# A change to a kernel

A Trainium2 kernel in raw Bass. Each change is traced through the code before it is run; then its result is given, and at the end why.

## The inputs

From the reference program:

~~~python
D_MODEL = 1024
BATCH = 1
SEQ = 512
DEPTH = 1
DEC_BATCH = 8
DEC_SEQ = 1
PAST_LEN = 4096
PAGE_SIZE = 128
D_A = D_MODEL
D_B = D_MODEL
D_C = D_MODEL
K_A = 3
K_B = 31
CHUNK = 128
C_GROUPS = 8
C_HEAD = D_C // C_GROUPS
N_BRANCH = 3
SPLIT_WIDTHS = (D_A, D_A, D_A, D_B, D_B, D_C, D_C, N_BRANCH * D_MODEL)
D_IN_TOTAL = 3 * D_A + 2 * D_B + 2 * D_C + N_BRANCH * D_MODEL
N_EXPERTS = 16
N_EXPERT_GROUPS = 4
EXPERTS_PER_GROUP = N_EXPERTS // N_EXPERT_GROUPS
TOP_K = 2
D_EXPERT = D_MODEL // 2
ALPHA = (2 * DEPTH) ** 0.25
BETA = (8 * DEPTH) ** -0.25
LN_EPS = 1e-5
kernel_name = 'parallel_conv_chunkmlp_moe_decode_step'
_drawn_inputs = setup_inputs
def setup_inputs(seed: int = 0) -> dict:
    key = jax.random.key(seed)
    ks = iter(jax.random.split(key, 40))
    f32 = jnp.float32
    def nrm(shape, scale):
        return jax.random.normal(next(ks), shape, f32) * scale
    return {
        'x_prompt': nrm((BATCH, SEQ, D_MODEL), 1.0),
        'x_sample': nrm((DEC_BATCH, DEC_SEQ, D_MODEL), 1.0),
        'state_conv_a': nrm((DEPTH, DEC_BATCH, K_A - 1, D_A), 1.0),
        'state_conv_b': nrm((DEPTH, DEC_BATCH, K_B - 1, D_B), 1.0),
        'w_in': nrm((DEPTH, D_MODEL, D_IN_TOTAL), D_MODEL ** -0.5),
        'conv_a_w': nrm((DEPTH, K_A, D_A), K_A ** -0.5),
        'w_a_out': nrm((DEPTH, D_A, D_MODEL), BETA * D_A ** -0.5),
        'conv_b_w': nrm((DEPTH, K_B, D_B), K_B ** -0.5),
        'conv_b_bias': nrm((DEPTH, D_B), 0.02),
        'norm_b_g': 1.0 + nrm((DEPTH, D_B), 0.1),
        'norm_b_b': nrm((DEPTH, D_B), 0.02),
        'w_b_out': nrm((DEPTH, D_B, D_MODEL), BETA * D_B ** -0.5),
        'v_norm_g': 1.0 + nrm((DEPTH, D_C), 0.1),
        'v_norm_b': nrm((DEPTH, D_C), 0.02),
        'w_spatial': nrm((DEPTH, C_GROUPS, CHUNK, CHUNK), CHUNK ** -0.5),
        'b_spatial': 1.0 + nrm((DEPTH, C_GROUPS, CHUNK), 0.1),
        'w_c_out': nrm((DEPTH, D_C, D_MODEL), BETA * D_C ** -0.5),
        'w_o': nrm((DEPTH, D_MODEL, D_MODEL), BETA * D_MODEL ** -0.5),
        'ln1_g': 1.0 + nrm((DEPTH, D_MODEL), 0.1),
        'ln1_b': nrm((DEPTH, D_MODEL), 0.02),
        'router_w': nrm((D_MODEL, N_EXPERTS), D_MODEL ** -0.5),
        'router_b': nrm((N_EXPERTS,), 0.01),
        'expert_w_gate': nrm((DEPTH, N_EXPERTS, D_MODEL, D_EXPERT), D_MODEL ** -0.5),
        'expert_w_up': nrm((DEPTH, N_EXPERTS, D_MODEL, D_EXPERT), D_MODEL ** -0.5),
        'expert_w_down': nrm((DEPTH, N_EXPERTS, D_EXPERT, D_MODEL), BETA * D_EXPERT ** -0.5),
        'ln2_g': 1.0 + nrm((DEPTH, D_MODEL), 0.1),
        'ln2_b': nrm((DEPTH, D_MODEL), 0.02),
    }
def setup_inputs(seed=0):
    import zlib
    import numpy as np
    out = dict(_drawn_inputs(seed))
    spreads = {}
    factors = {'norm_b_b': 8.0, 'v_norm_b': 2.778, 'ln2_b': 2.816, 'conv_b_bias': 3.829}
    for name, (base, spread) in spreads.items():
        noise = np.random.default_rng([zlib.crc32(name.encode()), seed]).standard_normal(out[name].shape)
        drawn = base * np.exp(spread * noise) if base else spread * noise
        out[name] = __import__('jax').numpy.asarray(drawn.astype(out[name].dtype))
    for name, factor in factors.items():
        out[name] = (out[name] * factor).astype(out[name].dtype)
    return out
~~~

## The kernel

This version passes the check below. Parts that the changes do not touch are left out, as marked.

~~~python
from contextlib import ExitStack
import concourse.bass as bass
from concourse import mybir
F32 = mybir.dt.float32
F32R = mybir.dt.float32r
BF16 = mybir.dt.bfloat16
I32 = mybir.dt.int32
ALU = mybir.AluOpType
ACT = mybir.ActivationFunctionType
AX = mybir.AxisListType
P = 128
D = 1024
KB = D // P
TP, TS = 512, 8
T = TP + TS
HALF = T // 2
NTB = 5
KA, KC = 3, 31
E, EF = 16, 512
FB = EF // P
# ... lines 21 to 27 stand in the diff
EPS = 1e-5
A_BG, A_CG, A_H, B_VAL, B_GATE, C_U, C_V, G_A, G_B, G_C = (D * i for i in range(10))
# ... lines 30 to 48 left out
    def __init__(self, eng, sem, start=0):
        self.eng, self.sem, self.base, self.n, self.var = eng, sem, start, 0, None
# ... lines 51 to 56 left out
    def wait(self, lag=0):
        self.eng.wait_ge(self.sem, self.value(lag))
    def enter(self, i, per):
        self.outer, self.per, self.var, self.n0 = self.n, per, i * per, self.n
# ... lines 61 to 68 left out
def build(nc, x_prompt, x_sample, state_conv_a, state_conv_b, w_in, conv_a_w, w_a_out, conv_b_w, conv_b_bias,
# ... lines 70 to 82 left out
    with ExitStack() as ctx:
# ... lines 84 to 93 left out
        def place(name, where, shape, dt=F32, plus=0):
            return nc.alloc_sbuf_tensor_at(name, shape, dt, offset=at[where] + plus)
# ... lines 96 to 101 left out
        def sem(name):
            return ctx.enter_context(nc.semaphore(name))
# ... lines 104 to 110 left out
        vt = place("vt", "Q_HI", [P, 4, D])
        sq = place("sq", "Q_LO", [P, KB, T])
        sq_h = place("sq_h", "RING", [P, KB, T])
        tails = place("tails", "Q_LO", [38, 3, D])
        raw = place("raw", "RING", [P, 2, KB, P])
        w_hi = place("w_hi", "RING", [P, 2, KB, P], F32R, plus=2 * D * 4)
        w_lo = place("w_lo", "RING", [P, 2, KB, P], F32R, plus=4 * D * 4)
        x_tok = place("x_tok", "V", [P, 4, D])
        rows = place("rows", "M", [NROWS, D])
        xs_tok = place("xs_tok", "M", [TS, D], plus=D * 4)
        sb_tok = place("sb_tok", "M", [120, 2, D], plus=2 * D * 4)
        ws_nat = place("ws_nat", "CB", [P, KB, P])
        sb_t = place("sb_t", "Q_LO", [P, KB, TS, KC - 1])
        WB = KB * EF * 4
        slot_at = ("P_HI", "X_HI", "Q_HI")
        w_e = {"gate": [place(f"w_gate{i}", r, [P, D * FB]) for i, r in enumerate(slot_at)],
               "up": [place(f"w_up{i}", r, [P, D * FB], plus=WB) for i, r in enumerate(slot_at)],
# ... lines 128 to 136 stand in the diff
        h_back = place("h_back", "Q_HI", [P, NTB, D])
        ln2_rows = place("ln2_rows", "Q_HI", [P, 2, D], plus=NTB * D * 4)
        ev = [sb(f"ev{i}", [P, T]) for i in range(5)]
        b_pad = sb("b_pad", [P, KC - 1 + T])
        a_pad = sb("a_pad", [P, KA - 1 + T])
        acc_b = sb("acc_b", [P, T])
        acc_a = sb("acc_a", [P, T])
        par = sb("par", [P, KB * NROWS])
        bs = sb("bs", [P, KB, P])
        w00 = sb("w00", [P, KB])
        ws_t = sb("ws_t", [P, KB, P])
        ident = sb("ident", [P, P])
        mean_w = sb("mean_w", [P, P])
        tail_b = sb("tail_b", [P, KB, 38])
# ... lines 151 to 154 left out
        std = sb("std", [P, T])
        sums_b = acc_b
        sums = acc_a
# ... lines 158 to 162 left out
        id_cols = sb("id_cols", [P, NTB, 2], BF16)
        probs, oh1, oh2, t1, t2, posm = (place(f"router{i}", "b_pad", [P, NTB, E], plus=i * NTB * E * 4) for i in range(6))
        e_off, c4 = sb("e_off", [P, NTB, E]), sb("c4", [P, NTB, E])
        mb = sb("mb", [P, NTB, E], BF16)
        g_m1, g_m2, g_t, g_best = (sb(f"g{i}", [P, NTB, GROUPS]) for i in range(4))
        s_max, s_sum, s_w1, s_w2, s_ps, s_t, s_slot = (sb(f"s{i}", [P, NTB]) for i in range(7))
        slot_a, slot_b = sb("slot_a", [P, NTB], I32), sb("slot_b", [P, NTB], I32)
        ids = sb("ids", [C, 2], I32)
# ... lines 171 to 183 stand in the diff
        agg = sb("agg", [P, 2, 4])
        assert cursor[0] <= nc.sbuf_usable_end - 64, (cursor[0], nc.sbuf_usable_end)
        pr = [ctx.enter_context(nc.psum_tensor(f"pr{i}", [P, 2, 512], F32)) for i in range(2)]
        work = [ctx.enter_context(nc.psum_tensor(f"work{i}", [P, 2, 512], F32)) for i in range(2)]
# ... lines 188 to 224 left out
        y_in = [sem(f"y_in{b}") for b in range(NTB)]
# ... lines 226 to 228 left out
        MATRICES = ("gate", "up", "down")
        class Pass:
            def __init__(self, tag):
                self.onehot_ready, self.ids_mm, self.ids_ready = sem(tag + "onehot"), sem(tag + "ids_mm"), sem(tag + "ids_ready")
                self.gathered = sem(tag + "gathered")
                self.turned, self.hs_hi_ready, self.hs_lo_ready = sem(tag + "turned"), sem(tag + "hs_hi"), sem(tag + "hs_lo")
                self.landed = {k: [sem(tag + f"{k}_in{i}") for i in range(3)] for k in MATRICES}
                self.hi = {k: sem(tag + f"{k}_hi") for k in MATRICES}
# ... lines 237 to 244 stand in the diff
        READ = {"rows": (setup_done, 1), "xs": (x_split, KB + 1), "sb0": (setup_done, 2), "sb1": (setup_done, 3),
                "ws0": (setup_done, 4), "ws1": (setup_done, 5), "meanV": (centred, 1), "varV": (std_ready, 1),
# ... lines 247 to 250 left out
        READ.update({f"ht{b}": (h_tok_ready, b + 1) for b in range(NTB)})
# ... lines 252 to 256 left out
            return eng.value_load(count_i[0:1, 0:1], min_val=0, max_val=T)
        def each_tile(eng, step):
# ... lines 259 to 269 stand in the diff
            sp.dma_start(xs_tok[:], x_sample[:, 0, :]).then_inc(x_in, 16)
            def load(slot, n, view, col):
                sp.wait_ge(w_split, n * 2 + 2)
                sp.sem_inc(loads_begun, 1)
                sp.dma_start(raw[:, slot], view[:, :, bass.ds(col, P)]).then_inc(raw_in[slot], 16)
# ... lines 275 to 277 left out
            def pairs(n0, gate, out_v):
                with sp.Fori(0, KB) as o:
                    load(0, o * 2 + n0, in_v, o * P + gate)
# ... lines 281 to 291 left out
            views = {"gate": (gate_v, KB), "up": (up_v, KB), "down": (down_v, FB)}
            def expert_load(ps, s, e, kind):
# ... lines 294 to 314 stand in the diff
                    n = P if b < 4 else TS
                    sp.wait_ge(h_tok_ready, b + 1)
                    sp.dma_start(h_rows[b * P:b * P + n, :], h_tok[b][:]).then_inc(h_stored, 16)
            early = [(e, kind) for e in (0, 1) for kind in MATRICES][:4]
            for i in range(KB):
                load(i % 2, N_WO + i, o_v, i * P)
                if i % 2 and i // 2 < len(early):
                    e, kind = early[i // 2]
# ... lines 323 to 326 left out
                    expert_load(first, e, e, kind)
            expert_load(first, 1, 1, "up")
            sp.wait_ge(proj_done, 2 + N_END)
            expert_load(first, 2, 2, "gate")
            expert_load(first, 2, 2, "up")
            expert_load(first, 1, 1, "down")
            h_out()
            expert_load(first, 2, 2, "down")
            sp.sem_inc(first.stored, 16)
            expert_pass(first, 0, 0)
# ... lines 337 to 342 left out
            with sp.If(n_max > C):
                store(first, E - 1, E - 1, 0)
                sp.wait_ge(first.stored, 16 * (E + 1))
                sp.sem_inc(further.stored, 16)
# ... lines 347 to 352 left out
                sp.wait_ge(further.stored, 16 * (E * (PASSES - 1) + 1))
                load_back()
            with sp.Else():
                load_back()
                store(first, E - 1, E - 1, 0)
                sp.wait_ge(first.stored, 16 * (E + 1))
                sp.nop()
            sp.sem_inc(y_read, 1)
# ... lines 361 to 370 left out
        def _(pool):
            chain = Tally(pool, pool_chain)
            pool.sem_inc(w_split, 4)
# ... lines 374 to 383 left out
            def lower(slot, n):
                for h in range(2):
                    k = slice(h * KB // 2, (h + 1) * KB // 2)
                    pool.wait_ge(w_rounded, n * 2 + (h + 1))
                    pool.tensor_tensor(w_lo[:, slot, k], raw[:, slot, k], w_hi[:, slot, k].bitcast(F32), ALU.subtract).then_inc(w_split, 1)
# ... lines 389 to 396 left out
            pool.iota(id_cols[:, :, 0], pattern=[[P, NTB]], base=0, channel_multiplier=0, allow_small_or_imprecise_dtypes=True)
            pool.iota(id_cols[:, :, 1], pattern=[[0, NTB]], base=0, channel_multiplier=1, allow_small_or_imprecise_dtypes=True)
            pool.iota(e_off[:], pattern=[[0, NTB], [C, E]], base=0, channel_multiplier=0, allow_small_or_imprecise_dtypes=True)
            pool.iota(c4[:].rearrange("p b (g i) -> p (b g) i", i=PER_GROUP), pattern=[[0, NTB * GROUPS], [-1, PER_GROUP]],
# ... lines 401 to 407 left out
            def gather(ps, m, t):
                pool.wait_ge(ps.ids_ready, t + 2)
                pool.wait_ge(ps.turned, t + 1)
# ... lines 411 to 437 stand in the diff
            def finish(table):
                pool.wait_ge(y_read, 1)
                pool.wait_ge(slots_ready, 2)
                def fetch(b):
                    n = P if b < 4 else TS
                    for dst, slot in ((y_a, slot_a), (y_b, slot_b)):
                        pool.indirect_dma_start(out=dst[0:n, b, :], out_offset=None, in_=table,
                                                in_offset=bass.IndirectOffsetOnAxis(ap=slot[0:n, b:b + 1], axis=0)).then_inc(y_in[b], 16)
                for b in range(NTB):
                    fetch(b)
                for b in range(NTB):
# ... lines 449 to 452 left out
            with pool.If(n_max > C):
                with pool.Fori(0, PASSES - 1) as q:
                    expert_pass(further, q * E)
# ... lines 456 to 459 left out
        def _(act):
            act.sem_inc(evacuated, 2)
# ... lines 462 to 467 left out
            act.dma_start(bs[:], b_spatial[0].partition_broadcast(P)).then_inc(spatial_in, 16)
# ... lines 469 to 472 left out
            def round_w(slot, use, n):
                act.wait_ge(raw_in[slot], use * 16 + 16)
                act.wait_ge(proj_done, n + 1)
                for h in range(2):
                    k = slice(h * KB // 2, (h + 1) * KB // 2)
                    act.activation(w_hi[:, slot, k], raw[:, slot, k], ACT.Copy).then_inc(w_rounded, 1)
# ... lines 479 to 481 left out
            def halves(ap):
                return ap.rearrange("p (h t) -> p h t", h=2)
            for j in range(KB):
                act.wait_ge(x_turned, j + 1)
                act.activation(x_hi[:, j, 0:TP], pr[j // 2 % 2][:, j % 2, :], ACT.Copy).then_inc(x_rounded, 1)
            act.wait_ge(round_done, DONE["xs"])
            act.activation(x_hi[:, :, TP:T], work[TILE["xs"]][:, 0, 0:KB * TS].rearrange("p (k s) -> p k s", s=TS),
                           ACT.Copy).then_inc(x_rounded, 1)
# ... lines 490 to 516 left out
            def singles(n0, m0, count, last=False):
# ... lines 518 to 523 left out
                if last:
                    for s in range(2):
# ... lines 526 to 529 left out
                        evacuate(n, pr[s], halves(ev[2 * s][:]))
            def root(name, k):
# ... lines 532 to 534 left out
                act.activation(halves(std[:]), work[TILE[name]][:, :, 0:HALF], ACT.Sqrt, bias=eps_t[:, 0:1]).then_inc(std_ready, 1)
# ... lines 536 to 540 left out
            for c in range(4):
                act.wait_ge(round_done, DONE[f"vt{c}"])
                act.activation(vt[:, c, :].rearrange("p (h t) -> p h t", h=2), work[TILE[f"vt{c}"]][:], ACT.Copy).then_inc(vt_ready, 1)
            for i, (name, k) in enumerate((("tailB", 38), ("tailA", 10), ("tailV", 8))):
                act.wait_ge(round_done, DONE[name])
                act.activation(tails[0:k, i, :].rearrange("p (h t) -> p h t", h=2), work[TILE[name]][0:k], ACT.Copy).then_inc(tails_ready, 1)
# ... lines 547 to 551 left out
            act.dma_start(new_v_sample[0, :, 0, :], tails[0:8, 2, :]).then_inc(tails_out, 16)
            singles(N_U, 8, 8)
# ... lines 554 to 571 stand in the diff
                               bias=par[:, k * NROWS + R_L1B:k * NROWS + R_L1B + 1]).then_inc(h_ready, 1)
            act.wait_ge(lg_turned, 1)
            act.activation(lg[0:E, :].rearrange("p (h t) -> p h t", h=2), work[TILE["logits"]][0:E, :, 0:HALF], ACT.Copy).then_inc(lg_ready, 1)
            act.wait_ge(logits_ready, 1)
            act.activation(probs[:], probs[:], ACT.Exp).then_inc(exp_ready, 1)
            for b in range(NTB):
                n = P if b < 4 else TS
                act.wait_ge(round_done, DONE[f"ht{b}"])
# ... lines 580 to 625 stand in the diff
                act.nop()
            with act.Else():
                act.nop()
            for b in range(NTB):
# ... lines 630 to 637 left out
        def _(pe):
            pe.sem_inc(proj_done, 2)
            pe.wait_ge(const_ready, 1)
            pe.wait_ge(x_in, 32)
            for j in range(KB):
                if j >= 4:
                    pe.wait_ge(x_split, j - 3)
                for b in range(4):
                    mm = pe.transpose(pr[j // 2 % 2][:, j % 2, b * P:(b + 1) * P], x_tok[:, b, j * P:(j + 1) * P], ident[:])
                mm.then_inc(x_turned, 1)
            pe.wait_ge(rows_in, 160)
            for k in range(KB):
                mm = pe.transpose(work[1][:, 0, k * NROWS:(k + 1) * NROWS], rows[:, k * P:(k + 1) * P], ident[0:NROWS, 0:NROWS])
            mm.then_inc(round_done, 1)
            for k in range(KB):
                mm = pe.transpose(work[0][:, 0, k * TS:(k + 1) * TS], xs_tok[:, k * P:(k + 1) * P], ident[0:TS, 0:TS])
# ... lines 654 to 746 left out
            for k in range(KB):
                pe.wait_ge(h_ready, k + 1)
                for h in range(2):
                    mm = pe.matmul(work[TILE["logits"]][0:E, h, 0:HALF], rw[:, k, :], m[:, k, h * HALF:(h + 1) * HALF],
# ... lines 751 to 753 left out
            for b in range(NTB):
                n = P if b < 4 else TS
                mm = pe.transpose(work[TILE["logits"]][0:n, 0, b * E:(b + 1) * E], lg[0:E, b * P:b * P + n], ident[0:E, 0:E])
            mm.then_inc(round_done, 1)
            for b in range(NTB):
                n = P if b < 4 else TS
                work_wait(pe, f"ht{b}")
                for k in range(KB):
                    mm = pe.transpose(work[TILE[f"ht{b}"]][0:n, k // 4, k % 4 * P:(k % 4 + 1) * P], m[:, k, b * P:b * P + n], ident[:])
# ... lines 763 to 766 left out
            for b in range(NTB):
                mm = pe.matmul(work[0][:, 0, b * E:(b + 1) * E], tri[:], mb[:, b, :], start=True, stop=(b == 0))
                for c in range(b):
                    mm = pe.matmul(work[0][:, 0, b * E:(b + 1) * E], ones_b[:], mb[:, c, :], start=False, stop=(c == b - 1))
            for b in range(NTB):
                mm = pe.matmul(work[0][:, 0, NTB * E:(NTB + 1) * E], ones_b[:], mb[:, b, :], start=(b == 0), stop=(b == NTB - 1))
            mm.then_inc(round_done, 1)
            def find_ids(ps, t):
# ... lines 775 to 839 stand in the diff
                    pe.wait_ge(further.y_ready, q * E + (E + 1))
# ... lines 841 to 845 left out
        def _(dve):
            chain = Tally(dve, dve_chain)
            last = [chain]
            def do(ins, tally=chain):
                tally.inc(ins)
                last[0] = tally
            def settle():
                last[0].wait()
            gates = Tally(dve, gated, 3)
            dve.sem_inc(gated, 3)
# ... lines 856 to 865 left out
            do(dve.memset(b_pad[:, 0:KC - 1], 0.0))
# ... lines 867 to 936 left out
            def centre(name, z):
                dve.wait_ge(round_done, DONE[name])
                for h in range(2):
                    part = z[:, :, h * HALF:(h + 1) * HALF]
# ... lines 941 to 957 left out
            def merge(n0, o, b, how):
                dve.wait_ge(evacuated, o * 2 + (n0 + 1 + 3))
                gate, prod = ev[2 * b], ev[2 * b + 1]
# ... lines 961 to 1057 left out
            def step(ins, tally=chain):
                do(ins, tally)
                settle()
# ... lines 1061 to 1079 left out
            step(dve.scalar_tensor_tensor(probs[:], oh1[:], -2.0, probs[:], ALU.mult, ALU.add))
            first_of(grp(probs), flat(g_m2), grp(oh2), flat(g_t), PER_GROUP)
            step(dve.tensor_tensor(g_t[:], g_m1[:], g_m2[:], ALU.add))
# ... lines 1083 to 1086 left out
            do(dve.tensor_tensor(mb[:, 0:4, :], oh1[:, 0:4, :], oh2[:, 0:4, :], ALU.add))
            do(dve.tensor_tensor(mb[0:TS, 4, :], oh1[0:TS, 4, :], oh2[0:TS, 4, :], ALU.add), to_mb)
            do(dve.tensor_tensor(g_m1[:], g_m1[:], g_best[:], ALU.mult))
            step(dve.tensor_tensor(g_m2[:], g_m2[:], g_best[:], ALU.mult))
            do(dve.tensor_reduce(s_w1[:], g_m1[:], AX.X, ALU.add))
            step(dve.tensor_reduce(s_w2[:], g_m2[:], AX.X, ALU.add))
            step(dve.tensor_tensor(s_sum[:], s_w1[:], s_w2[:], ALU.add))
# ... lines 1094 to 1099 left out
            do(dve.tensor_copy(pos[:], work[0][:, 0, 0:NTB * E].rearrange("p (b e) -> p b e", e=E)))
            step(dve.tensor_reduce(s_ps[:, 0:1], work[0][:, 0, NTB * E:(NTB + 1) * E], AX.X, ALU.max))
            do(dve.tensor_copy(count_i[:], s_ps[:, 0:1]), to_count)
            step(dve.tensor_tensor(posm[:], pos[:], mb[:], ALU.mult))
            step(dve.scalar_tensor_tensor(posm[:], mb[:], -1.0, posm[:], ALU.add, ALU.add))
            def mark(ps, e):
                dve.tensor_tensor(onehot[:], rep(iota, 1, NTB), posm[:, :, bass.ds(e, 1)].to_broadcast([P, NTB, C]),
                                  ALU.is_equal).then_inc(ps.onehot_ready, 1)
# ... lines 1108 to 1162 stand in the diff
                do(dve.tensor_tensor(t2[:], oh[:], e_off[:], ALU.mult))
                do(dve.tensor_tensor(probs[:], oh[:], pos[:], ALU.mult))
                settle()
                do(dve.tensor_reduce(s_slot[:], t2[:], AX.X, ALU.add))
                step(dve.tensor_reduce(s_ps[:], probs[:], AX.X, ALU.add))
                step(dve.tensor_tensor(s_slot[:], s_slot[:], s_ps[:], ALU.add))
                for k in range(1, PASSES):
                    step(dve.tensor_scalar(s_t[:], s_ps[:], float(k * C), float(E * C - C), ALU.is_ge, ALU.mult))
                    step(dve.tensor_tensor(s_slot[:], s_slot[:], s_t[:], ALU.add))
                step(dve.tensor_copy(out[:], s_slot[:]), to_slots)
# ... lines 1173 to 1179 stand in the diff
                    dve.wait_ge(more_posm, q + 1)
                    expert_pass(further, q * E)
# ... lines 1182 to 1185 left out
            def combine(b):
# ... lines 1187 to 1191 left out
                step(dve.scalar_tensor_tensor(a, a, s_w1[0:n, b:b + 1], h_back[0:n, b, :], ALU.mult, ALU.add))
                step(dve.scalar_tensor_tensor(a, y_b[0:n, b, :], s_w2[0:n, b:b + 1], a, ALU.mult, ALU.add))
# ... lines 1194 to 1200 left out
            def shift(b):
                n, s = P if b < 4 else TS, b % 2
                dve.wait_ge(fin_g, b + 1)
                do(dve.tensor_tensor(fin[0:n, b, :], fin[0:n, b, :], ln2_rows[0:n, 1, :], ALU.add), to_fin)
            last[0] = chain
# ... lines 1206 to 1230 left out
~~~

## The check

Each version is built for the chip and then run in the instruction-level simulator with its race detector on. The run must end, and the outputs must be finite and agree with the reference within bounds. A version can fail by a data race, a semaphore race, a deadlock, NaN or inf, wrong values, a read of memory that it has not written, or a refusal by the build. The simulator fills memory that was never written with NaN and refuses most reads of bytes that still belong to an earlier tile.

## Change 1, to the kernel above

~~~diff
--- before.py
+++ after.py
@@ -21,7 +21,9 @@
 GROUPS, PER_GROUP = 4, 4
 CH = 4
 CW = D * FB // CH
-BY_POOL = {"gate": (1, 3), "up": (1,), "down": (1,)}
+BY_POOL = {"gate": (1, 3), "up": (1, 3), "down": (1,)}
+RING_AT = {"gate": (0, 1, 2, 3), "up": (4, 5, 0, 1), "down": (2, 3, 4, 5), "last": (0, 1, 2, 3)}
+N_RING = 6
 C = 96
 PASSES = -(-T // C)
 ALPHA = 2.0 ** 0.25
@@ -128,9 +130,7 @@
                "down": [place(f"w_down{i}", r, [P, D * FB], plus=2 * WB) for i, r in enumerate(slot_at)]}
         w_e_lo = {kind: [place(f"w_{kind}_lo{i}", r, [P, D * FB], F32R, plus=j * WB) for i, r in enumerate(slot_at)]
                   for j, kind in enumerate(("gate", "up", "down"))}
-        ring = place("ring", "RING", [P, CH, CW], F32R)
-        hs = place("hs", "RING", [C, D], plus=4 * D * 4)
-        y_out = place("y_out", "RING", [C, D], plus=5 * D * 4)
+        ring = place("ring", "RING", [P, N_RING, CW], F32R)
         y_a = place("y_a", "X_HI", [P, NTB, D])
         y_b = place("y_b", "X_HI", [P, NTB, D], plus=NTB * D * 4)
         fin = place("fin", "Q_HI", [P, NTB, D], plus=(NTB + 2) * D * 4)
@@ -171,13 +171,14 @@
         count_i = sb("count_i", [P, 1], I32)
         h_tok = [place("h_tok0", "RING", [P, D], plus=4 * D * 4), place("h_tok1", "RING", [P, D], plus=5 * D * 4),
                  place("h_tok2", "bs", [P, D]), place("h_tok3", "ws_t", [P, D]), place("h_tok4", "ev0", [TS, D])]
-        hs_hi = place("hs_hi", "ev0", [P, 2, KB, C], F32R)
-        hs_lo = place("hs_lo", "bs", [P, 2, KB, C], F32R)
-        silu = place("silu", "ev3", [C, EF])
-        u = place("u", "acc_b", [C, EF])
+        hs_x = [place("hs_x0", "ev0", [P, KB, 2, C], F32R), place("hs_x1", "bs", [P, KB, 2, C], F32R)]
+        hs = place("hs", "tail_b", [C, D])
+        silu = place("silu", "ev3", [P, FB, C])
         u_hi = place("u_hi", "ev4", [P, FB, C], F32R, plus=C * 4)
-        u_lo = place("u_lo", "acc_a", [P, FB, C], F32R)
-        onehot = place("onehot", "std", [P, NTB, C], BF16)
+        y_out = place("y_out", "b_pad", [C, D], plus=6 * NTB * E * 4)
+        u = place("u", "b_pad", [P, FB, C], plus=6 * NTB * E * 4 + D * 4)
+        u_lo = place("u_lo", "b_pad", [P, FB, C], F32R, plus=6 * NTB * E * 4 + D * 4 + FB * C * 4)
+        onehot = place("onehot", "b_pad", [P, NTB, C], BF16, plus=6 * NTB * E * 4 + D * 4 + 2 * FB * C * 4)
         iota = ev[4][:, 0:C]
         lg = ev[3]
         stats = sb("stats", [P, 2, 2, 6])
@@ -237,8 +238,8 @@
                 self.lo_dve = {k: sem(tag + f"{k}_lo_dve") for k in MATRICES}
                 self.lo_pool = {k: sem(tag + f"{k}_lo_pool") for k in MATRICES}
                 self.done = {k: sem(tag + f"{k}_done") for k in MATRICES}
-                self.silu_ready, self.u_ready, self.y_ready = sem(tag + "silu"), sem(tag + "u"), sem(tag + "y_ready")
-                self.u_turned, self.u_hi_ready, self.u_lo_ready = sem(tag + "u_turned"), sem(tag + "u_hi"), sem(tag + "u_lo")
+                self.gate_summed, self.silu_ready, self.up_summed = sem(tag + "gate_summed"), sem(tag + "silu"), sem(tag + "up_summed")
+                self.u_ready, self.u_hi_ready, self.u_lo_ready, self.y_ready = sem(tag + "u"), sem(tag + "u_hi"), sem(tag + "u_lo"), sem(tag + "y_ready")
                 self.stored = sem(tag + "stored")
         first, further = Pass("first_"), Pass("more_")
         block = ctx.enter_context(nc.Block())
@@ -259,11 +260,28 @@
             step(0, 0, 0)
             with eng.Fori(0, 2) as i:
                 for m in range(1, 7):
-                    step(i * 6 + m, m, i * 2 + m // 3)
+                    step(i * 6 + m, m, i * 2)
             for e in (13, 14, 15):
-                step(e, e, e // 3)
+                step(e, e, 0)
         def chunk(kind, slot, i, of=w_e):
-            return of[kind][slot][:, i * CW:(i + 1) * CW]
+            whole = of[kind][slot][:]
+            if kind == "down":
+                return whole[:, i * CW:(i + 1) * CW].rearrange("p (k f) -> p k f", f=P)
+            return whole.rearrange("p (k f) -> p k f", f=EF)[:, :, i * P:(i + 1) * P]
+        def rounded(kind, i, last=False):
+            return ring[:, RING_AT["last" if last else kind][i]].rearrange("p (k f) -> p k f", f=P)
+        def halves_of(t):
+            return t[:, :, 0:4 * C].rearrange("p b (j h t) -> p b j t h", j=2, h=2)
+        def by_bank(t):
+            return t[:].rearrange("p (b j) t -> p b j t", b=2)
+        def before_chunk(ps, kind, i, t, last=False):
+            if last:
+                return (ps.done["up"], t * CH + CH) if i < 2 else (ps.done["down"], t * CH + i - 1)
+            if kind == "gate":
+                return (ps.done["up"], (t - 1) * CH + i + 3) if i < 2 else (ps.done["down"], (t - 1) * CH + i - 1)
+            if kind == "up":
+                return (ps.done["down"], (t - 1) * CH + i + 3) if i < 2 else (ps.done["gate"], t * CH + i - 1)
+            return (ps.done["gate"], (t + 1) * CH + i + 3) if i < 2 else (ps.done["up"], (t + 1) * CH + i - 1)
         @block.sync
         def _(sp):
             sp.dma_start(x_tok[:], x_prompt[0].rearrange("(b p) n -> p b n", p=P)).then_inc(x_in, 16)
@@ -294,21 +312,20 @@
                 view, k = views[kind]
                 sp.dma_start(w_e[kind][s][:].rearrange("p (k n) -> p k n", k=k), view[:, bass.ds(e * k, k), :]).then_inc(ps.landed[kind][s], 16)
             def reload(ps, s, e, kind, t):
-                sp.wait_ge(ps.done[kind], t * CH + CH)
+                sp.wait_ge(ps.done[kind], t * CH + (2 * CH if kind == "down" else CH))
                 expert_load(ps, s, e + 3, kind)
             def store(ps, e, t, row0):
                 sp.wait_ge(ps.y_ready, t + 2)
                 sp.dma_start(y_rows[bass.ds(e * C + row0, C), :], y_out[:]).then_inc(ps.stored, 16)
             def expert_pass(ps, row0, n0):
-                def step(e, m, third):
+                def step(e, m, i2):
                     if m <= 12:
                         reload(ps, m % 3, e, "gate", e + n0)
+                        reload(ps, m % 3, e, "up", e + n0)
                     if m:
                         if m <= 13:
                             reload(ps, (m - 1) % 3, e - 1, "down", e + n0 - 1)
                         store(ps, e - 1, e + n0 - 1, row0)
-                    if m <= 12:
-                        reload(ps, m % 3, e, "up", e + n0)
                 each_tile(sp, step)
             def h_out():
                 for b in range(NTB):
@@ -411,27 +428,28 @@
                 pool.sem_inc(gathers_begun, 1)
                 pool.indirect_dma_start(out=hs[:], out_offset=None, in_=h_rows,
                                         in_offset=bass.IndirectOffsetOnAxis(ap=ids[:, m % 2:m % 2 + 1], axis=0)).then_inc(ps.gathered, 16)
-            def low_parts(ps, kind, s, t):
+            def low_parts(ps, kind, s, t, last=False):
                 for i in BY_POOL[kind]:
                     pool.wait_ge(ps.hi[kind], t * CH + (i + 1))
-                    pool.tensor_tensor(chunk(kind, s, i, w_e_lo), chunk(kind, s, i), ring[:, i].bitcast(F32), ALU.subtract).then_inc(ps.lo_pool[kind], 1)
+                    pool.tensor_tensor(chunk(kind, s, i, w_e_lo), chunk(kind, s, i), rounded(kind, i, last).bitcast(F32),
+                                       ALU.subtract).then_inc(ps.lo_pool[kind], 1)
             def expert_pass(ps, n0):
                 gather(ps, 0, n0)
-                def step(e, m, third):
+                if ps is further:
+                    low_parts(ps, "gate", 0, n0)
+                def step(e, m, i2):
                     t = e + n0
-                    if m or ps is further:
-                        low_parts(ps, "gate", m % 3, t)
                     if m == 0:
                         gather(ps, 1, t + 1)
-                        low_parts(ps, "up", 0, t)
-                    else:
-                        low_parts(ps, "down", (m - 1) % 3, t - 1)
+                    low_parts(ps, "up", m % 3, t)
                     if m <= 13:
                         gather(ps, m, t + 2)
                     if m:
-                        low_parts(ps, "up", m % 3, t)
+                        low_parts(ps, "down", (m - 1) % 3, t - 1)
+                    if m < 15:
+                        low_parts(ps, "gate", (m + 1) % 3, t + 1)
                 each_tile(pool, step)
-                low_parts(ps, "down", 0, n0 + (E - 1))
+                low_parts(ps, "down", 0, n0 + (E - 1), last=True)
             low_parts(first, "gate", 0, 0)
             pool.wait_ge(h_stored, 16 * NTB)
             expert_pass(first, 0)
@@ -554,18 +572,17 @@
             gate_pairs(N_GC, 16, 8, with_b=True)
             gate_pairs(N_GB, 24, 8)
             singles(N_WO, 32, 8, last=True)
-            def rounded_parts(ps, kind, s, use, t, before=None, chunks=range(CH)):
+            def rounded_parts(ps, kind, s, use, t, free=(), last=False):
                 act.wait_ge(ps.landed[kind][s], use * 16 + 16)
-                for i in chunks:
-                    if before:
-                        prev, tp = before
-                        act.wait_ge(ps.done[prev], tp * CH + (i + 1))
-                    act.activation(ring[:, i], chunk(kind, s, i), ACT.Copy).then_inc(ps.hi[kind], 1)
+                for i in range(CH):
+                    if i not in free:
+                        act.wait_ge(*before_chunk(ps, kind, i, t, last))
+                    act.activation(rounded(kind, i, last), chunk(kind, s, i), ACT.Copy).then_inc(ps.hi[kind], 1)
             for k in range(KB):
                 act.wait_ge(h_centred, k + 1)
                 act.activation(sq_h[:, k, :], m[:, k, :], ACT.Square).then_inc(sq_h_ready, 1)
             root("varH", 2)
-            rounded_parts(first, "gate", 0, 0, 0)
+            rounded_parts(first, "gate", 0, 0, 0, free=range(CH))
             for k in range(KB):
                 act.wait_ge(h_white, k + 1)
                 act.activation(m[:, k, :], m[:, k, :], ACT.Identity, scale=par[:, k * NROWS + R_L1G:k * NROWS + R_L1G + 1],
@@ -580,46 +597,40 @@
                 act.activation(h_tok[b][:].rearrange("p (h t) -> p h t", h=2), work[TILE[f"ht{b}"]][0:n], ACT.Copy).then_inc(h_tok_ready, 1)
             def tokens_in(ps, m, t):
                 act.wait_ge(ps.turned, t + 2)
-                act.activation(hs_hi[:, m % 2].rearrange("p (h k) t -> p h (k t)", h=2), work[0][:, :, 0:KB // 2 * C], ACT.Copy).then_inc(ps.hs_hi_ready, 1)
-            def u_in(ps, t):
-                act.wait_ge(ps.u_turned, t + 1)
-                act.activation(u_hi[:].rearrange("p f t -> p (f t)"), pr[1][:, 0, 0:FB * C], ACT.Copy).then_inc(ps.u_hi_ready, 1)
+                act.activation(hs_x[m % 2][:, :, 0, :].rearrange("p (h k) t -> p h k t", h=2),
+                               work[0][:, :, 0:KB // 2 * C].rearrange("p h (k t) -> p h k t", t=C), ACT.Copy).then_inc(ps.hs_hi_ready, 1)
+            def gate_silu(ps, t):
+                act.wait_ge(ps.gate_summed, t + 2)
+                act.activation(silu[:], silu[:], ACT.Silu).then_inc(ps.silu_ready, 1)
             def rows_out(ps, t):
-                act.wait_ge(ps.done["down"], t * CH + CH)
+                act.wait_ge(ps.done["down"], t * CH + 2 * CH)
                 act.wait_ge(ps.stored, t * 16 + 16)
                 act.activation(y_out[:].rearrange("p (h n) -> p h n", h=2), work[1][0:C], ACT.Copy).then_inc(ps.y_ready, 1)
             def expert_pass(ps, n0, uses):
-                def step(e, m, third):
-                    t, s, last_s = e + n0, m % 3, (m - 1) % 3
-                    third_before = third - 1 if m % 3 == 0 else third
-                    if m or ps is further:
-                        rounded_parts(ps, "gate", s, third + uses[s], t, before=("up", t - 1) if m else None)
+                if ps is further:
+                    act.wait_ge(ps.done["down"], n0 * CH + CH)
+                    rounded_parts(ps, "gate", 0, uses[0], n0, free=range(CH))
+                def step(e, m, i2):
+                    t, s, last_s, next_s = e + n0, m % 3, (m - 1) % 3, (m + 1) % 3
                     if m == 0:
                         tokens_in(ps, 0, t)
-                        rounded_parts(ps, "up", s, uses[s], t, before=("gate", t))
-                    else:
-                        use = third_before + uses[last_s]
-                        rounded_parts(ps, "down", last_s, use, t - 1, before=("gate", t), chunks=range(CH - 1))
-                        u_in(ps, t - 1)
-                        rounded_parts(ps, "down", last_s, use, t - 1, before=("gate", t), chunks=(CH - 1,))
+                    rounded_parts(ps, "up", s, i2 + m // 3 + uses[s], t, free=() if m else (0, 1))
                     if m < 15:
                         tokens_in(ps, m + 1, t + 1)
-                    act.wait_ge(ps.done["gate"], t * CH + CH)
-                    act.wait_ge(ps.u_ready, t + 1)
-                    act.activation(silu[:], pr[0][0:C, 0, :], ACT.Silu).then_inc(ps.silu_ready, 1)
+                    gate_silu(ps, t)
                     if m:
-                        rounded_parts(ps, "up", s, third + uses[s], t, before=("down", t - 1))
+                        rounded_parts(ps, "down", last_s, i2 + (m - 1) // 3 + uses[last_s], t - 1)
+                    if m < 15:
+                        rounded_parts(ps, "gate", next_s, i2 + (m + 1) // 3 + uses[next_s], t + 1)
+                    if m:
                         rows_out(ps, t - 1)
                 each_tile(act, step)
-                rounded_parts(ps, "down", 0, uses[0] + 5, n0 + (E - 1), before=("up", n0 + (E - 1)))
-                u_in(ps, n0 + (E - 1))
+                rounded_parts(ps, "down", 0, uses[0] + 5, n0 + (E - 1), last=True)
                 rows_out(ps, n0 + (E - 1))
-            act.sem_inc(first.silu_ready, 1)
             act.sem_inc(first.y_ready, 1)
             expert_pass(first, 0, (0, 0, 0))
             n_max = further_passes(act)
             with act.If(n_max > C):
-                act.sem_inc(further.silu_ready, 1)
                 act.sem_inc(further.y_ready, 1)
                 with act.Fori(0, PASSES - 1) as q:
                     expert_pass(further, q * E, (q * 6, q * 5, q * 5))
@@ -775,65 +786,70 @@
                 pe.wait_ge(ps.onehot_ready, t + 1)
                 pe.wait_ge(ps.ids_ready, t + 1)
                 for b in range(NTB):
-                    mm = pe.matmul(pr[1][0:C, 1, 0:2], onehot[:, b, :], id_cols[:, b, :], start=(b == 0), stop=(b == NTB - 1))
+                    mm = pe.matmul(pr[1][0:C, 1, 448:450], onehot[:, b, :], id_cols[:, b, :], start=(b == 0), stop=(b == NTB - 1))
                 mm.then_inc(ps.ids_mm, 1)
             def turn(ps, t):
                 pe.wait_ge(ps.gathered, t * 16 + 16)
                 for k in range(KB):
                     mm = pe.transpose(work[0][:, k // 4, k % 4 * C:(k % 4 + 1) * C], hs[:, k * P:(k + 1) * P], ident[0:C, 0:C])
                 mm.then_inc(ps.turned, 1)
-            def product(ps, kind, s, t, hi, lo, out, halves):
-                k_of = CW // (halves * 512)
+            def low_wait(ps, kind, i, t):
+                by_pool = i in BY_POOL[kind]
+                mine = BY_POOL[kind] if by_pool else [j for j in range(CH) if j not in BY_POOL[kind]]
+                pe.wait_ge((ps.lo_pool if by_pool else ps.lo_dve)[kind], t * len(mine) + (list(mine).index(i) + 1))
+            def into(ps, kind, s, t, x, out):
                 for i in range(CH):
-                    by_pool = i in BY_POOL[kind]
-                    mine = BY_POOL[kind] if by_pool else [j for j in range(CH) if j not in BY_POOL[kind]]
-                    pe.wait_ge((ps.lo_pool if by_pool else ps.lo_dve)[kind], t * len(mine) + (list(mine).index(i) + 1))
-                    w_lo_i, w_hi_i = chunk(kind, s, i, w_e_lo), ring[:, i]
-                    for kk in range(k_of):
-                        k = i * k_of + kk
-                        for h in range(halves):
-                            cols = slice(kk * 512 * halves + h * 512, kk * 512 * halves + (h + 1) * 512)
-                            for x, w in ((hi, w_hi_i), (hi, w_lo_i), (lo, w_hi_i)):
-                                mm = pe.matmul(out(h), x[:, k, :], w[:, cols], start=(k == 0 and x is hi and w is w_hi_i),
-                                               stop=(k == k_of * CH - 1 and x is lo))
+                    low_wait(ps, kind, i, t)
+                    hi_w, lo_w = rounded(kind, i), chunk(kind, s, i, w_e_lo)
+                    cols = i % 2 * 2 * C
+                    both, first_half = out[:, i // 2, cols:cols + 2 * C], out[:, i // 2, cols:cols + C]
+                    for k in range(KB):
+                        if k < KB - 1:
+                            pe.matmul(both, hi_w[:, k, :], x[:, k].rearrange("p h t -> p (h t)"), start=(k == 0), stop=False)
+                            pe.matmul(first_half, lo_w[:, k, :], x[:, k, 0, :], start=False, stop=False)
+                        else:
+                            pe.matmul(first_half, lo_w[:, k, :], x[:, k, 0, :], start=False, stop=False)
+                            mm = pe.matmul(both, hi_w[:, k, :], x[:, k].rearrange("p h t -> p (h t)"), start=False, stop=True)
                     mm.then_inc(ps.done[kind], 1)
-            def down(ps, s, t):
+            def down(ps, s, t, last=False):
                 pe.wait_ge(ps.u_lo_ready, t + 1)
                 pe.wait_ge(ps.y_ready, t + 1)
-                product(ps, "down", s, t, u_hi, u_lo, lambda h: work[1][0:C, h, :], 2)
-            def turn_u(ps, t):
-                pe.wait_ge(ps.u_ready, t + 2)
-                for f in range(FB):
-                    mm = pe.transpose(pr[1][:, 0, f * C:(f + 1) * C], u[:, f * P:(f + 1) * P], ident[0:C, 0:C])
-                mm.then_inc(ps.u_turned, 1)
+                for i in range(CH):
+                    low_wait(ps, "down", i, t)
+                    hi_w, lo_w = (v.rearrange("p k f -> p (k f)") for v in (rounded("down", i, last), chunk("down", s, i, w_e_lo)))
+                    for h in range(2):
+                        cols = slice(h * 512, (h + 1) * 512)
+                        for x, w in ((u_hi, hi_w), (u_hi, lo_w), (u_lo, hi_w)):
+                            mm = pe.matmul(work[1][0:C, h, :], x[:, i, :], w[:, cols], start=(i == 0 and x is u_hi and w is hi_w),
+                                           stop=(i == CH - 1 and x is u_lo))
+                    mm.then_inc(ps.done["down"], 1)
             def expert_pass(ps, n0):
                 find_ids(ps, n0)
                 find_ids(ps, n0 + 1)
                 turn(ps, n0)
-                def step(e, m, third):
+                def step(e, m, i2):
                     t, s = e + n0, m % 3
-                    x_hi_t, x_lo_t = hs_hi[:, m % 2], hs_lo[:, m % 2]
                     pe.wait_ge(ps.hs_lo_ready, t + 1)
-                    pe.wait_ge(ps.silu_ready, t + 1)
-                    product(ps, "gate", s, t, x_hi_t, x_lo_t, lambda h: pr[0][0:C, 0, :], 1)
+                    pe.wait_ge(ps.gate_summed, t + 1)
+                    into(ps, "gate", s, t, hs_x[m % 2], pr[0])
                     if m <= 13:
                         find_ids(ps, t + 2)
-                    if m:
-                        turn_u(ps, t - 1)
                     if m < 15:
                         turn(ps, t + 1)
+                    pe.wait_ge(ps.up_summed, t + 1)
+                    into(ps, "up", s, t, hs_x[m % 2], pr[1])
                     if m:
                         down(ps, (m - 1) % 3, t - 1)
-                    product(ps, "up", s, t, x_hi_t, x_lo_t, lambda h: pr[0][0:C, 1, :], 1)
                 each_tile(pe, step)
-                turn_u(ps, n0 + (E - 1))
-                down(ps, 0, n0 + (E - 1))
+                down(ps, 0, n0 + (E - 1), last=True)
             pe.sem_inc(first.turned, 1)
+            pe.sem_inc(first.done["down"], CH)
             pe.wait_ge(h_tok_ready, NTB)
             expert_pass(first, 0)
             n_max = further_passes(pe)
             with pe.If(n_max > C):
                 pe.sem_inc(further.turned, 1)
+                pe.sem_inc(further.done["down"], CH)
                 pe.wait_ge(first.y_ready, E + 1)
                 with pe.Fori(0, PASSES - 1) as q:
                     expert_pass(further, q * E)
@@ -1108,55 +1124,64 @@
             def take_ids(ps, m, t):
                 dve.wait_ge(ps.ids_mm, t + 1)
                 with nc.allow_low_precision(reason="whole numbers"):
-                    dve.tensor_reduce(ids[:, m % 2:m % 2 + 1], pr[1][0:C, 1, 0:2], AX.X, ALU.add).then_inc(ps.ids_ready, 1)
-            def low_parts(ps, kind, s, t, chunks=range(CH)):
+                    dve.tensor_reduce(ids[:, m % 2:m % 2 + 1], pr[1][0:C, 1, 448:450], AX.X, ALU.add).then_inc(ps.ids_ready, 1)
+            def low_parts(ps, kind, s, t, last=False, chunks=range(CH)):
                 for i in chunks:
                     if i not in BY_POOL[kind]:
                         dve.wait_ge(ps.hi[kind], t * CH + (i + 1))
-                        dve.tensor_tensor(chunk(kind, s, i, w_e_lo), chunk(kind, s, i), ring[:, i].bitcast(F32), ALU.subtract).then_inc(ps.lo_dve[kind], 1)
+                        dve.tensor_tensor(chunk(kind, s, i, w_e_lo), chunk(kind, s, i), rounded(kind, i, last).bitcast(F32),
+                                          ALU.subtract).then_inc(ps.lo_dve[kind], 1)
             def tokens_low(ps, m, t):
                 dve.wait_ge(ps.hs_hi_ready, t + 1)
-                part = lambda x: x[:, m % 2].rearrange("p (h k) t -> p h (k t)", h=2)
-                dve.tensor_tensor(part(hs_lo), work[0][:, :, 0:KB // 2 * C], part(hs_hi).bitcast(F32), ALU.subtract).then_inc(ps.hs_lo_ready, 1)
+                part = lambda h: hs_x[m % 2][:, :, h, :].rearrange("p (h k) t -> p h k t", h=2)
+                dve.tensor_tensor(part(1), work[0][:, :, 0:KB // 2 * C].rearrange("p h (k t) -> p h k t", t=C), part(0).bitcast(F32),
+                                  ALU.subtract).then_inc(ps.hs_lo_ready, 1)
+            def gate_sum(ps, t):
+                dve.wait_ge(ps.done["gate"], t * CH + CH)
+                dve.tensor_reduce(by_bank(silu), halves_of(pr[0]), AX.X, ALU.add).then_inc(ps.gate_summed, 1)
             def gated_product(ps, t):
-                dve.wait_ge(ps.silu_ready, t + 2)
                 dve.wait_ge(ps.done["up"], t * CH + CH)
-                dve.tensor_tensor(u[:], silu[:], pr[0][0:C, 1, :], ALU.mult).then_inc(ps.u_ready, 1)
-            def u_low(ps, t):
+                dve.tensor_reduce(by_bank(u), halves_of(pr[1]), AX.X, ALU.add).then_inc(ps.up_summed, 1)
+                dve.wait_ge(ps.silu_ready, t + 1)
+                dve.wait_ge(ps.up_summed, t + 2)
+                dve.tensor_tensor(u[:], u[:], silu[:], ALU.mult).then_inc(ps.u_ready, 1)
+            def u_parts(ps, t):
+                dve.wait_ge(ps.u_ready, t + 1)
+                dve.wait_ge(ps.done["down"], t * CH + CH)
+                dve.tensor_copy(u_hi[:], u[:]).then_inc(ps.u_hi_ready, 1)
                 dve.wait_ge(ps.u_hi_ready, t + 1)
-                dve.tensor_tensor(u_lo[:].rearrange("p f t -> p (f t)"), pr[1][:, 0, 0:FB * C],
-                                  u_hi[:].rearrange("p f t -> p (f t)").bitcast(F32), ALU.subtract).then_inc(ps.u_lo_ready, 1)
+                dve.tensor_tensor(u_lo[:], u[:], u_hi[:].bitcast(F32), ALU.subtract).then_inc(ps.u_lo_ready, 1)
             def expert_pass(ps, n0):
                 mark(ps, 0)
                 take_ids(ps, 0, n0)
                 mark(ps, 1)
                 take_ids(ps, 1, n0 + 1)
-                def step(e, m, third):
+                low_parts(ps, "gate", 0, n0)
+                def step(e, m, i2):
                     t = e + n0
-                    low_parts(ps, "gate", m % 3, t)
-                    if m:
-                        gated_product(ps, t - 1)
+                    if m == 0:
+                        tokens_low(ps, 0, t)
                     if m <= 13:
                         mark(ps, e + 2)
-                    if m:
-                        low_parts(ps, "down", (m - 1) % 3, t - 1, range(CH - 1))
-                        u_low(ps, t - 1)
-                        low_parts(ps, "down", (m - 1) % 3, t - 1, (CH - 1,))
-                    else:
-                        tokens_low(ps, 0, t)
-                        low_parts(ps, "up", 0, t)
+                    low_parts(ps, "up", m % 3, t)
                     if m <= 13:
                         take_ids(ps, m, t + 2)
+                    gate_sum(ps, t)
+                    if m:
+                        low_parts(ps, "down", (m - 1) % 3, t - 1, chunks=(0,))
                     if m < 15:
                         tokens_low(ps, m + 1, t + 1)
                     if m:
-                        low_parts(ps, "up", m % 3, t)
+                        low_parts(ps, "down", (m - 1) % 3, t - 1, chunks=range(1, CH))
+                    gated_product(ps, t)
+                    if m < 15:
+                        low_parts(ps, "gate", (m + 1) % 3, t + 1)
+                    u_parts(ps, t)
                 each_tile(dve, step)
-                gated_product(ps, n0 + (E - 1))
-                low_parts(ps, "down", 0, n0 + (E - 1))
-                u_low(ps, n0 + (E - 1))
+                low_parts(ps, "down", 0, n0 + (E - 1), last=True)
             dve.sem_inc(first.ids_ready, 1)
-            dve.sem_inc(first.u_ready, 1)
+            dve.sem_inc(first.gate_summed, 1)
+            dve.sem_inc(first.up_summed, 1)
             dve.wait_ge(const_ready, 4)
             expert_pass(first, 0)
             for oh, out in ((oh1, slot_a), (oh2, slot_b)):
@@ -1173,7 +1198,8 @@
             n_max = further_passes(dve)
             with dve.If(n_max > C):
                 dve.sem_inc(further.ids_ready, 1)
-                dve.sem_inc(further.u_ready, 1)
+                dve.sem_inc(further.gate_summed, 1)
+                dve.sem_inc(further.up_summed, 1)
                 dve.wait_ge(first.y_ready, E + 1)
                 with dve.Fori(0, PASSES - 1) as q:
                     dve.tensor_scalar(posm[:], posm[:], -float(C), None, ALU.add).then_inc(more_posm, 1)
~~~

### Trace

1. Hunks in order.
 - Constants: BY_POOL["up"] becomes (1, 3); RING_AT and N_RING = 6 are new.
 - Placements: `ring` grows to 6 slots; `hs` moves to tail_b, `y_out`, `u`, `u_lo`, `onehot` to b_pad, `hs_x` to ev0 and bs, `silu` stays at ev3.
 - Semaphores: gate_summed and up_summed replace u_turned.
 - each_tile passes `i * 2`; helpers chunk, rounded, halves_of, by_bank, before_chunk.
 - SP: reload thresholds and order. Pool: low_parts order. ACT: rounded_parts, gate_silu, rows_out.
 - PE: ids at pr[1] columns 448:450, transposed products `into`, `down`, presets of done["down"].
 - DVE: gate_sum, gated_product, u_parts, presets.

2. Ring space. CW = 1024*4/4 = 1024 floats, 4096 bytes. Six slots are 24 KiB at RING. The old ring took 16 KiB, with hs at 4*D*4 and y_out at 5*D*4, so RING held 6*D*4 = 24 KiB already. h_tok0 and h_tok1 sit at slots 4 and 5. Does a ring write to 4 or 5 meet the h_tok store DMA? The first such write is "up" chunk 0 at t = 0, with `free=(0, 1)`. ACT reaches it after tokens_in, which waits turned >= 2: the preset 1 plus turn(0). turn waits gathered 16, and that gather stands behind Pool's `wait_ge(h_stored, 16 * NTB)`. Closed.

3. b_pad size: [P, 30+520] = 550 floats, 2200 bytes. Six router tiles take 6*5*16*4 = 1920 bytes. y_out at 1920 takes 4096, u 4*96*4 = 1536, u_lo 1536, onehot 5*96*2 = 960: end 10048. The tiles following b_pad are a_pad (522*4 = 2088), acc_b (2080) and acc_a (2080): 2200+2088+2080+2080 = 8448. Then par begins: KB*NROWS*4. NROWS is in a left-out line; R_* rows cover 3 + 31 conv rows and several vectors, and rows_in 160 counts ten DMAs, so NROWS is about 40 or more and par about 1280 bytes or more, to roughly 9728 or beyond, then bs at that point. onehot starts at 9088 and ends at 10048. If cursor alignment is plain, onehot overlaps par and perhaps the first bytes of bs.

4. Does that overlap matter? par ends at 8448 + 32*NROWS. onehot ends at 10048, so bs is untouched if NROWS >= 50. Count the rows of the conv weights and vectors: KA 3, KC 31, conv_b_bias, norm_b_g, norm_b_b, v_norm_g, v_norm_b, ln1_g, ln1_b: 3+31+7 = 41; ln2 has its own ln2_rows. Ten DMAs of 16 give 160: conv_a, conv_b, those seven make nine, and one more. With 41, par is 1312 bytes and ends at 9760; onehot's last 288 bytes then lie in bs. bs holds hs_x1 and h_tok2. `hs_x1` is [P, 8, 2, 96] = 6144 bytes from bs on, so onehot's columns for b = 3 and 4 would share its first bytes. The same could be said of the order in which `sb` places tiles: b_pad, a_pad, acc_b, acc_a, par, bs is the order printed.

5. The sum of step 4 depends on NROWS. rows is placed at M with [NROWS, D], and transposes write `work[1][:, 0, k * NROWS...]` for 8 k in one bank of 512 floats, so NROWS <= 64. With 43 to 49 rows the overlap remains; from 50 it is gone. DMA count 160/16 = ten: if the matrices are two and eight are vectors, 34+8 = 42. An additional vector cannot be seen. The line is left out, so this overlap cannot be decided from what is printed. `sb` may also pad or order otherwise.

6. hs at tail_b: tail_b is 8*38*4 = 1216 bytes, hs 4096 bytes; the following `sb` tiles (left-out lines, then std of 2080) take the rest. What lies between is lines 151 to 154, left out. eps_t and ones_b may stand there. If ones_b or tri (256 bytes each) lie there, their last use is the position counts before pe find_ids; the first gather comes after ids from mark, after those. rw is read before too. Closed for those.

7. hs_x0 at ev0: 6144 bytes over ev0 to ev2 (6240 bytes). silu at ev3: [P,4,96] = 1536, lg earlier. u_hi at ev4 plus 384: 1536+384 = 1920 <= 2080. h_tok4 at ev0 is stored before gathers. Closed.

8. PSUM layout. `into` writes pr[0] bank i//2, columns (i%2)*192 up to +192, so 384 used; ids at 448:450 in pr[1] bank 1. `start=(k == 0)` on chunk 1 clears bits of the bank while chunk 0 is finished: chunk 0's data stay, harmless. For ids in bank 1 of pr[1], find_ids(t+2) runs between into gate and into up; PE is in order, and the start flag clears only bits, by the Trainium skill's PSUM page. The first-half matmul accumulates after `both` set the bits at k = 0. At k = 7 the last is `both`. Each chunk is right: hi_w*(hi+lo) plus lo_w*hi.

9. Collisions. DVE take_ids(t+2) reads pr[1] bank 1 while PE writes up: pe `into(up)` chunks 2 and 3 write bank 1. PE's wait before is up_summed t+1, for the earlier tile's sum. Does anything order take_ids(t+2)'s read before up chunk 2? DVE order at step t: low_parts up (chunks 0, 2), then take_ids. PE up chunk 2 waits lo_dve["up"] at t*2+2, which DVE gives before take_ids is issued. PE then writes bank 1 while DVE may read ids. chunk 3 too. In the old code ids lay in pr[1] bank 1 alone. Is there another wait in PE between? hs_lo_ready t+1 and gate_summed t+1 are earlier; turn(t+1) waits gathered, (t+1)*16+16, the previous gather. low_wait for chunk 3 waits Pool's lo_pool["up"] t*2+2, and Pool issues it before gather(t+2). Nothing waits for ids_ready t+3 until find_ids(t+3) in the next step, which waits ids_ready of its own t.

10. The interleave, t = 1: PE runs find_ids(3), turn(2), then up chunks 0, 1, 2. DVE passes low_parts up chunk 2, adds to lo_dve["up"] = 4, and next executes take_ids waiting ids_mm. ids_mm came already. PE waiting on lo_dve 4 may start chunk 2 at the moment DVE starts the reduce: PE must first run chunks 0 and 1, but if lo_pool for chunk 1 came early and PE stands at chunk 2, both touch pr[1] bank 1, quadrants 0 to 2, with no wait between. Columns differ (448:450 against 0:192), yet the PSUM page says any two engines in one bank and quadrant collide whatever the columns.

11. Could the order close otherwise? At m = 14 and 15 there are no ids. For m <= 13 PE chunk 2 needs only lo_dve, not ids_ready. The ACT chain: up chunk 3's rounding waits done["gate"], not ids. DVE is in program order, so its chunk 2 subtraction precedes take_ids, and nothing that PE waits for in bank 1 follows take_ids. So no semaphore orders them. Whether a detector works by vector clocks or by actual overlap, the logical order is absent; by bytes alone the columns are disjoint, which only a bank rule catches.

12. Other waits. done["down"] preset 4: reload down waits t*4+8, rows_out t*4+8, u_parts t*4+4 i.e. down of t-1. before_chunk gate i<2 waits up (t-1)*4+i+3: slot 0 last held up chunk 2, done count (t-1)*4+3; right. down i<2 uses slots 2, 3, previously gate t+1's chunks 2, 3? The down of t-1 calls with t-1, so gate (t)*4+i+3; right. "up" i<2 waits down (t-1)*4+i+3: slots 4, 5 last held down t-2 chunks 2, 3, with the preset 4+(t-2)*4+i+3; equal. Gate i≥2: slots 2, 3 last held down t-2 chunks 0, 1: 4+(t-2)*4+i-1; equal.

13. Deadlock: DVE gate_sum(t) waits gate done; PE gate(t) waits gate_summed t+1 (preset 1, so sum t-1). PE up waits up_summed t+1. DVE gated_product precedes u_parts(t), which waits down(t-1), which PE issues after up(t). ACT down rounding of t-1 follows gate_silu(t), which needs gate_sum(t); DVE issues that earlier. ACT's gate t+1 chunk 2 waits down (t-1) chunk 0, available from PE after up(t). DVE low_parts gate t+1 then waits hi; no cycle. silu is overwritten by gate_sum(t+1) after the product on DVE: between them u_parts(t) waits u_ready t+1, the product's own increment.

14. Forecast: the PSUM bank 1 of pr[1], read by take_ids while `into` writes up chunks 2 and 3, is unordered by any printed wait. The undecided onehot overlap with bs ranks below. Sums, presets and ring slots hold, so a race is the likeliest failure, with a pass if bank sharing is not met.

Verdict before the run: it fails with a data race (chance of passing: 42 in 100).

### Result

The version failed with a data race.

~~~text
PsumBankConflict: PSUM bank conflict (core 0): PE WRITE(pr1) and the earlier DVE READ(pr1) both use PSUM bank 3, partitions 0-31, and nothing orders them: the earlier instruction is DVE instruction #619 and engine PE is only synchronized with DVE instructions through #618.
Prior Instruction I-10455 : DVE TensorReduce wait:S[first_ids_mm]>=3 out=[dt.int32@ids_145_set:[[2, 96], [1, 1]]] in=[dt.float32@pr1_set+960:[[1024, 96], [1, 2]]] op=AluOpType.add axis=AxisListType.X  update:S[first_ids_ready]++1
Current Instruction I-5525 :  PE Matmult wait:S[first_up_lo_dve]>=2 out=[dt.float32@pr1_set+512:[[1024, 128], [1, 192]]] in=[dt.float32r@hs_x0_152_set:[[1536, 128], [1, 192]], dt.float32r@ring_90_set:[[6144, 128], [1, 128]]] start_tensor_calc=True stop_tensor_calc=False tile_size=(128, 128) tile_position=(0, 0) 
~~~

## Trying a fix

Steps 9 to 11 found this. At t = 0, DVE #619 is `take_ids` of tile 2 (`first_ids_mm` >= 3), and I-5525 opens `up` chunk 2 in `pr1`, waiting only for `first_up_lo_dve` >= 2. With the preset, that read brings `ids_ready` to t + 4.

~~~diff
--- before.py
+++ after.py
@@ -838,4 +838,6 @@
                         turn(ps, t + 1)
                     pe.wait_ge(ps.up_summed, t + 1)
+                    if m <= 13:
+                        pe.wait_ge(ps.ids_ready, t + 4)
                     into(ps, "up", s, t, hs_x[m % 2], pr[1])
                     if m:
~~~

PE now starts `up` only after the ids read. No cycle arises: before `take_ids` DVE needs `up` chunks 0 and 2 rounded, for which `gate` products suffice, and `find_ids(ps, t + 2)` stands earlier on PE. The next increment follows a later `find_ids`, so the count is safe. Tiles 14 and 15 read no ids. The main risk is a hidden overlap: `onehot` with `bs`, or `hs` with tiles whose lines are left out. Chance of passing: 72 in 100.

The patched version passed the check.

The pass confirms that the missing wait was the fault; the patched version was not run on a chip. The patch cures it and adds more order than needed: `up` chunks 0 and 1 write bank 0 of `pr[1]`, yet now also wait for the ids read, and so lose that overlap. "for which `gate` products suffice" is false: for m > 0, `up` chunk 0 also waits for `done["down"]`. At t = 1 the preset of 4 meets that wait, and after it the products of tile t-2 do, which PE issues before the `gate` products of tile t. So no cycle arises there.

## Why change 1 failed

The case turns on the rule of the PSUM page of the Trainium skill: two engines are kept apart by bank and quadrant, so disjoint columns do not help. An increment by the instruction in front of the read says nothing of the read itself.

Before the change, the ids had bank 1 of `pr[1]` to themselves in the expert passes, because the up product wrote `pr[0]`.

A chip can be harmed. If PE already stands at chunk 2, the end of the subtraction before `take_ids` frees the matmul while the reduce is next on DVE's queue. The skill page says that such overlap raises `PSUM_COLLISION` and mostly returns wrong data to the reader (not run).

The trace in hindsight. Steps 9 to 11 decided it: they name the read, the writing chunk and the missing order. The run met the pair already at t = 0; step 10 worked t = 1, with the same gap.

Step 9 is false in "Nothing waits for ids_ready t+3 until find_ids(t+3)": with the preset of 1, `take_ids(t+2)` raises `ids_ready` to t+4, and `find_ids(t+3)` waits for t+4. The conclusion stands.

Steps 3 to 5 rested on a guessed NROWS and a left-out `sb`, and step 6 on left-out lines. The overlap of `onehot` with `bs` stayed open. The patched version changes no placement and passed, so the simulator found no unordered access or wrong value there; whether the bytes overlap stays unprinted.

To carry over. When a change moves a matmul's output into a PSUM bank that also holds a small result read by another engine, find the wait that orders that read before the new write, by bank and quadrant rather than by column. An increment by an instruction just ahead of the read on the reader's queue does not cover the read.
